# A change to a kernel

A Trainium2 kernel in Tile. Each change is traced through the code before it is run; then its result is given, and at the end why.

## The inputs

From the reference program:

~~~python
D_MODEL = 2048
BATCH = 1
SEQ = 128
DEPTH = 2
DEC_BATCH = 1
DEC_SEQ = 128
PAST_LEN = 128
GRID_W = 64
N_MIXERS = 2
N_HYENA = (DEPTH + 1) // 2
N_RET = DEPTH // 2
D_FF = 4 * D_MODEL
EPS = 1e-6
HYENA_ORDER = 2
FILTER_BANDS = 16
FILTER_EMB = 1 + 2 * FILTER_BANDS
FILTER_WIDTH = 64
DECAY_FAST_PCT = 0.3
DECAY_SLOW_PCT = 1.5
DECAY_TARGET = 1e-2
MIN_DECAY = math.log(DECAY_TARGET) / DECAY_SLOW_PCT
MAX_DECAY = math.log(DECAY_TARGET) / DECAY_FAST_PCT
RET_HEADS = 8
RET_DK = D_MODEL // RET_HEADS
RET_DV = 2 * D_MODEL // RET_HEADS
RET_CHUNK = 128
ROPE_BASE = 10000.0
kernel_name = "hyena_retnet_prefix_dit_step"
~~~

The reference program's inputs, by name, type and shape:

~~~text
x_prompt: float32 [1, 128, 2048]
x_sample: float32 [1, 128, 2048]
state_ret: float32 [1, 1, 2, 8, 256, 512]
c: float32 [1, 2048]
c_ctx: float32 [2048]
w_ada: float32 [2, 2048, 12288]
b_ada: float32 [2, 12288]
norm_g: float32 [2, 2, 2048]
final_g: float32 [2048]
hy_w_in: float32 [1, 2048, 6144]
hy_b_in: float32 [1, 6144]
hy_conv_w: float32 [1, 3, 6144]
hy_conv_b: float32 [1, 6144]
hy_f_w1: float32 [1, 33, 64]
hy_f_b1: float32 [1, 64]
hy_f_w2: float32 [1, 64, 64]
hy_f_b2: float32 [1, 64]
hy_f_w3: float32 [1, 64, 64]
hy_f_b3: float32 [1, 64]
hy_f_freq: float32 [1, 3, 64]
hy_f_wout: float32 [1, 64, 8192]
hy_f_skip: float32 [1, 2, 2048]
hy_w_out: float32 [1, 2048, 2048]
hy_b_out: float32 [1, 2048]
ret_w_qkvg: float32 [1, 2048, 12288]
ret_decay: float32 [1, 2, 8]
ret_gn_g: float32 [1, 4096]
ret_w_o: float32 [1, 4096, 2048]
mlp_w1: float32 [2, 2048, 8192]
mlp_w2: float32 [2, 8192, 2048]
~~~

## The kernel

This version passes the check below. Parts that the changes do not touch are left out, as marked.

~~~python
import math
from collections import deque
from contextlib import ExitStack
import numpy as np
import concourse.bass as bass
import concourse.tile as tile
from concourse import mybir
from concourse._compat import with_exitstack
F32 = mybir.dt.float32
F32R = mybir.dt.float32r
AF = mybir.ActivationFunctionType
ALU = mybir.AluOpType
PSUM = bass.MemoryType.PSUM
P = 128
D = 2048
KT = 16
EPS = 1e-6
# ... lines 18 to 28 stand in the diff
for _name, _cnt in (("b_in", 48), ("taps", 144), ("conv_b", 48), ("b_out", 16), ("norm_g", 64),
                    ("final_g", 16), ("gn_g", 32), ("b_ada", 192), ("c", 32), ("decay", 16), ("t", 1)):
    _COLS[_name] = (_n, _cnt)
    _n += _cnt
NCOL = _n
_HC = {"ident": 0, "ones": 128, "C": 256, "nS": 384, "C1": 512, "S": 640, "Ci": 768, "nSi": 896}
# ... lines 35 to 40 left out
    def tile(self, *a, **k):
        return self.pool.tile(*a, **k)
@with_exitstack
def hybrid_trunk_kernel(ctx: ExitStack, tc, a):
    nc = tc.nc
    V, S, T, G = nc.vector, nc.scalar, nc.tensor, nc.gpsimd
    ctx.enter_context(tc.manual_schedule())
    per = ctx.enter_context(tc.tile_pool(name="per", bufs=1))
    rawp = ctx.enter_context(tc.tile_pool(name="raw", bufs=NRAW))
    splp = ctx.enter_context(tc.tile_pool(name="spl", bufs=LOOK + 1))
# ... lines 51 to 58 stand in the diff
    xT = [per.tile([P, 2, 256], F32, name=f"xT{i}") for i in range(8)]
    def col(name, i, n=1):
        o = _COLS[name][0] + i
        return cols[:, o:o + n]
    def hcm(name):
        o = _HC[name]
        return hc[0][:, o:o + 128] if o < 256 else hc[1][:, o - 256:o - 128]
    def x_of(j):
        return xT[j // 2][:, j % 2, :]
# ... lines 68 to 77 left out
    modT = [per.tile([P, 6, KT, 2], F32, name=f"mod{l}") for l in range(2)]
    Amod = [per.tile([P, 2, KT, 2], F32, name=f"amod{l}") for l in range(2)]
    gbo = per.tile([P, KT, 2], F32, name="gbo")
    plan = []
    loads = []
    sums = deque()
    stream = {"dma": 0, "unit": 0, "live": 0, "look": LOOK}
    raws = {}
    uses = {}
    ready = deque()
    ada_state = {}
    halved = set()
    def key(u):
        if u[0] != "w":
            return u[1:5]
        return (u[1], u[2]) if u[1] in halved else u[1]
    def close_plan():
        seen = set()
        for u in plan:
# ... lines 97 to 100 left out
            if k not in seen:
                seen.add(k)
                if u[0] != "w":
                    src = a["w_ada"][k]
                else:
                    src = a[u[1][0]][u[1][1:]]
                    if u[1] in halved:
                        src = src[:, 1024 * u[2]:1024 * u[2] + 1024]
                loads.append((k, src))
    def dma_more():
        while stream["dma"] < len(loads) and stream["live"] < NRAW:
            k, src = loads[stream["dma"]]
            t = rawp.tile([P, 2048], F32, tag="raw", name="raw")
            nc.sync.dma_start(out=t[:, 0:src.shape[-1]], in_=src)
            raws[k] = t
            stream["dma"] += 1
            stream["live"] += 1
    def used(k):
        uses[k] -= 1
        if uses[k] == 0:
            del raws[k]
            stream["live"] -= 1
            dma_more()
    def ada_finish(l, v, half, ps):
        ks = slice(8 * half, 8 * half + 8)
        tr = nrm.tile([P, 8, 32], F32, tag="adatr", name="adatr")
        V.transpose(out=tr.rearrange("p k m -> p (k m)"), in_=ps)
# ... lines 128 to 142 left out
    def add_bias_out(j):
        x = x_of(j)
        for r in range(2):
            S.activation(out=x[:, r * 128:(r + 1) * 128], in_=x[:, r * 128:(r + 1) * 128], func=AF.Identity,
                         bias=gbo[:, j, r:r + 1], scale=1.0)
    def ada_state_of(u):
# ... lines 149 to 152 left out
        st_ = ada_state[k]
        st_["left"] -= 1
        return st_
    def ada_mm(st_, lhsT, rhs, last):
        if "ps" not in st_:
            st_["ps"] = pside.tile([P, 256], F32, tag="s", name="ada_ps")
# ... lines 159 to 179 left out
    def ada_pe(u):
        st_ = ada_state_of(u)
# ... lines 182 to 186 left out
    def ada_dve(u):
        st_ = ada_state_of(u)
        _, l, v, half, i, k, r = u
        w = raws[u[1:5]].rearrange("p (k c) -> p k c", k=2)
        kt = 2 * i + k
        if "acc" not in st_:
            while sums:
                sums.popleft()()
            st_["acc"] = adap.tile([P, 2, 1024], F32, tag="adaacc", name="adaacc")
        acc = st_["acc"][:, r]
        sc = cact[:, kt, r:r + 1]
# ... lines 198 to 204 left out
    def consume():
        if stream["unit"] >= len(plan):
            return False
        dma_more()
        if plan[stream["unit"]] is None:
            stream["unit"] += 1
            return True
        u = plan[stream["unit"]]
        stream["unit"] += 1
        if u[0] == "ap":
            ada_pe(u)
            return True
# ... lines 217 to 238 stand in the diff
            if callable(more):
                pending.append(more)
    def at(delay, f):
        clock["seq"] += 1
        side.append((clock["step"] + delay, clock["seq"], f))
        side.sort(key=lambda e: e[:2])
    def run_one():
        side.pop(0)[2]()
    def tick():
        clock["step"] += 1
        while side and side[0][0] <= clock["step"]:
# ... lines 250 to 253 left out
    def order(n, n_half, lead=LEAD):
        lead = min(lead, n) if n_half > 1 else 0
        return ([(t, h) for h in range(n_half) for t in range(lead)]
                + [(t, h) for t in range(lead, n) for h in range(n_half)])
    def products(acc, w, x, first, last):
        wh, wl = w
        T.matmul(acc, wh, x[:, 0:256], start=first, stop=False)
        T.matmul(acc, wh, x[:, 256:512], start=False, stop=False)
        T.matmul(acc, wl, x[:, 0:256], start=False, stop=last)
    def next_w():
# ... lines 264 to 272 stand in the diff
                accs[t] = pacc.tile([P, 256], F32, tag="acc", name="acc")
            elif t < FIRST // 2:
                bank = pacc.tile([P, 512], F32, tag="acc", name="acc2")
                clear(bank)
                accs[t], accs[t + FIRST // 2] = bank[:, 0:256], bank[:, 256:512]
                opens[t] = opens[t + FIRST // 2] = False
        def done(t):
            pending.append(lambda ev=evacs[t], acc=accs.pop(t): ev(acc))
        def step(t, hf):
# ... lines 282 to 294 stand in the diff
        def group(hf):
            ws_ = [(t, next_w()) for t in range(LEAD)]
            if hf == 0:
                for t, _ in ws_:
                    open_acc(t)
            for k in range(8):
                for t, (wh, wl) in ws_:
                    products(accs[t], (wh[:, k, :], wl[:, k, :]), act(hf * 8 + k), hf == 0 and k == 0,
                             hf == n_half - 1 and k == 7 and clear is None)
        if first is not None:
            for t, hf in todo[:FIRST]:
                first(t)
# ... lines 307 to 310 left out
            todo = todo[FIRST + LEAD:]
        elif mid is not None:
            todo = todo[LEAD:]
# ... lines 314 to 322 left out
            todo = todo[LEAD:]
        for t, hf in todo:
            step(t, hf)
    def gemm_v(act, ev):
        accs = [pacc.tile([P, 512], F32, tag="acc", name="accv") for _ in range(2)]
        for i in range(8):
            while not ready:
                consume()
            _, wh, wl = ready.popleft()
            wh, wl = (w.rearrange("p (k c) n -> p k (c n)", k=2) for w in (wh, wl))
            for k in range(2):
                x = act(2 * i + k)
                first, last = i == 0 and k == 0, i == 7 and k == 1
                for r in range(2):
                    hi, lo = (x[:, o + r * 128:o + (r + 1) * 128] for o in (0, 256))
# ... lines 338 to 345 left out
    def fill():
        if stream["unit"] < len(plan) and plan[stream["unit"]] is not None and plan[stream["unit"]][0] == "ap":
            consume()
    def top_up():
        while len(ready) < stream["look"] and consume():
            pass
    sq_acc = [None]
    def warm(func):
        t = nrm.tile([P, 1], F32, tag="warm", name="warm")
        S.activation(out=t, in_=eps, func=func)
    def residual(l, vec, j, acc, last):
        x = x_of(j)
        for r in range(2):
# ... lines 359 to 366 stand in the diff
            S.activation(out=sq_acc[0], in_=x_of(0), func=AF.Square)
            return
        sq = nrm.tile([P, 256], F32, tag="sq", name="sq")
        if j == 15:
            V.tensor_tensor(out=sq, in0=x_of(j), in1=x_of(j), op=ALU.mult)
        else:
            S.activation(out=sq, in_=x_of(j), func=AF.Square)
        if j < 15:
            V.tensor_tensor(out=sq_acc[0], in0=sq_acc[0], in1=sq, op=ALU.add)
        else:
            sq_acc.append(sq)
    def rstd_a():
        ps = pside.tile([P, 2], F32, tag="s", name="ms_ps")
# ... lines 380 to 385 left out
        S.activation(out=rt, in_=ps, func=AF.Sqrt, bias=eps)
# ... lines 387 to 398 left out
    def norm_mod(l, h, pool):
# ... lines 400 to 402 left out
        rstd = rstd_b(dg)
        for _ in range(FILL):
            fill()
        tiles = []
        norm_tiles(l, h, rstd, pool, NORM_SEQ[0], tiles)
        def mid():
# ... lines 409 to 461 stand in the diff
        return out + extra[j:] + main[len(main) - tail:]
    def ada(l, vs, n_pe, lead=0):
        out = []
        for half in range(2):
            for v in vs:
                for i in range(8):
                    if (i + 1) * n_pe // 8 > i * n_pe // 8 or (half == 0 and v == vs[0] and i < lead):
                        out.append(("ap", l, v, half, i))
                    else:
                        out += [("ad", l, v, half, i, k, r) for k in range(2) for r in range(2)]
                if n_pe < 8:
                    out += [None] * 4
        return out
    def mlp_plan(l):
        out = []
        for q in range(4):
            out += ws("w1", lambda t, h: (("w1", l, 16 * q + t), h), 16, 2)
            out += ws("w2", lambda t, h: (("w2", l, q, t), h), 16, 2)
        return out
    def wo_plan(g):
        return [("w", ("w_o", g, t // 2), t % 2) for t in range(16)]
    ret_plan = [[], []]
    for h in range(8):
        for lo, n in ((0, 4), (4, 4), (8, 4)):
            if lo == 4:
                ret_plan[h > 2] += [("w", ("w_qkvg", h, 4 + i // 2), i % 2) for i in range(8)]
            else:
                ret_plan[h > 2] += ws("w_qkvg", lambda t, hf: (("w_qkvg", h, lo + t), hf), n, 2)
# ... lines 490 to 498 stand in the diff
            plan += first[n:FIRST + LEAD]
            n = FIRST
        plan.append(u)
# ... lines 502 to 510 stand in the diff
        plan += main[:LEAD if n else 0] + extra[:n] + weave(main[LEAD if n else 0:], extra[n:], 8 if n else 0, tail)
    close_plan()
    lg = per.tile([P, 16], F32, name="lg")
    kdec = per.tile([P, 16], F32, name="kdec")
    def log_decays():
        e = [nrm.tile([P, 16], F32, name=f"lge{i}") for i in range(4)]
        dec = col("decay", 0, 16)
        S.activation(out=e[0], in_=dec, func=AF.Abs)
        S.activation(out=e[0], in_=e[0], func=AF.Exp, scale=-1.0)
        V.tensor_scalar(out=e[1], in0=e[0], scalar1=2.0, scalar2=None, op0=ALU.add)
        V.reciprocal(e[1], e[1])
        V.tensor_tensor(out=e[1], in0=e[1], in1=e[0], op=ALU.mult)
        V.tensor_tensor(out=e[2], in0=e[1], in1=e[1], op=ALU.mult)
# ... lines 524 to 527 left out
        V.tensor_tensor(out=e[3], in0=e[3], in1=e[1], op=ALU.mult)
        V.tensor_scalar(out=e[0], in0=dec, scalar1=0.0, scalar2=None, op0=ALU.min)
        V.scalar_tensor_tensor(out=lg, in0=e[3], scalar=-2.0, in1=e[0], op0=ALU.mult, op1=ALU.add)
        for d in range(2):
            S.activation(out=kdec[:, 8 * d:8 * d + 8], in_=lg[:, 8 * d:8 * d + 8], func=AF.Exp,
                         scale=kcol[:, d:d + 1])
    with ExitStack() as hy:
        up = hy.enter_context(tc.tile_pool(name="hy_u", bufs=8))
# ... lines 536 to 545 left out
        S.dma_start(out=h3[64:65, :], in_=a["fsmall"][0:1, 326:454])
        S.dma_start(out=hc[0], in_=a["hc"][:, 0:256])
# ... lines 548 to 560 left out
        S.activation(out=cact.rearrange("p k r -> p (k r)"), in_=col("c", 0, 32), func=AF.Silu)
# ... lines 562 to 570 left out
        V.tensor_tensor(out=fb[0:64], in0=freq, in1=fbias, op=ALU.mult)
        hcur = [featT]
        def sin_layer(i):
# ... lines 574 to 576 left out
            S.activation(out=arg[0:64], in_=ps[0:64, 0:128], func=AF.Identity, scale=freq[:, i:i + 1],
                         bias=fb[0:64, i:i + 1])
# ... lines 579 to 590 left out
            dst = h3 if i == 2 else fl.tile([P, 128], F32, tag=f"hf{i}", name="hf")
# ... lines 592 to 613 left out
        rs0 = {}
# ... lines 615 to 624 left out
        h0 = []
        es = ExitStack()
        nt = es.enter_context(tc.tile_pool(name="nt0", bufs=4))
# ... lines 628 to 636 left out
        for u in range(16):
# ... lines 638 to 640 left out
            consume()
            if u in (0, 2):
                sin_layer(1 + u // 2)
            if u >= 4 and u % 3 != 1:
                filters()
            if 5 <= u < 9:
                for j in range(4):
                    square(4 * (u - 5) + j)
            if u == 11:
# ... lines 650 to 658 stand in the diff
        def clear_bank(bank):
            T.matmul(bank, row1[0:1, P:], win[0:1, 0:512], start=True, stop=False)
        def ahead(t):
            if 0 < t < FIRST - 2:
                filters()
            if t == FIRST - 2:
                stream["look"] = 1
            if t == FIRST - 1:
                stream["look"] = 0
                end = 32 + FIRST + LEAD
                while stream["unit"] < end:
# ... lines 670 to 680 stand in the diff
            hs.pool = hy.enter_context(tc.tile_pool(name="hy_s", bufs=1))
            for i in range(NPJ):
                t = hs.tile([P, 2, 130], F32, name=f"pj{i}")
                G.memset(t[:, :, 0:1], 0.0)
                G.memset(t[:, :, 129:130], 0.0)
                pjs.append(t)
        hs = _Late()
        NPJ = 6
        pjs = []
        zt = {}
# ... lines 691 to 697 stand in the diff
                         bias=col("b_in", n), scale=1.0)
            dst = xbs[b][:, part, i]
            t0 = hs.tile([P, 2, 128], F32, tag="cv", name="cv", bufs=2)
            S.activation(out=t0, in_=pj[:, :, 1:129], func=AF.Identity, scale=col("taps", 48 + n),
                         bias=col("conv_b", n))
            V.scalar_tensor_tensor(out=t0, in0=pj[:, :, 0:128], scalar=col("taps", n), in1=t0,
                                   op0=ALU.mult, op1=ALU.add)
            V.scalar_tensor_tensor(out=dst, in0=pj[:, :, 2:130], scalar=col("taps", 96 + n), in1=t0,
                                   op0=ALU.mult, op1=ALU.add)
            if part == 0 and i == 1:
                hy_queue(b)
        def hy_queue(b):
            xb = xbs[b]
            st = {"src": xb[:, 0]}
            def tr():
                ps = pside.tile([P, 2, 2, 128], F32, tag="s", name="vt_ps")
# ... lines 714 to 727 stand in the diff
                V.tensor_tensor(out=m[1], in0=ub, in1=kb, op=ALU.mult)
                V.tensor_tensor(out=m[0], in0=m[0], in1=m[1], op=ALU.subtract)
                V.tensor_tensor(out=m[1], in0=ua, in1=kb, op=ALU.mult)
                V.tensor_tensor(out=m[2], in0=ub, in1=ka, op=ALU.mult)
                V.tensor_tensor(out=m[1], in0=m[1], in1=m[2], op=ALU.add)
                st["y"] = (m[0], m[1])
            def inv(o):
                ps = pside.tile([P, 2, 2, 128], F32, tag="s", name="y_ps")
                ya, yb = st["y"]
                for i in range(2):
                    for r in range(2):
                        T.matmul(ps[:, i, r, :], ya[:, r, 128 * i:128 * i + 128], hcm("Ci"), start=True, stop=False)
                        T.matmul(ps[:, i, r, :], yb[:, r, 128 * i:128 * i + 128], hcm("nSi"), start=False, stop=True)
                z = hs.tile([P, 2, 2, 128], F32, tag="z", name="z", bufs=1)
                V.tensor_tensor(out=z, in0=ps, in1=xb[:, 1 + o], op=ALU.mult)
                st["src"] = z
            def fin():
                z = up.tile([P, 2, 512], F32R, tag="u", name="zt")
                src = st["src"].rearrange("p i r t -> p i (r t)")
# ... lines 747 to 769 stand in the diff
            up = es.enter_context(tc.tile_pool(name=f"mlp_u{l}", bufs=9))
            act, mid = norm_mod(l, 1, up)
            ms = es.enter_context(tc.tile_pool(name=f"mlp_s{l}", bufs=2))
            ma = es.enter_context(tc.tile_pool(name=f"mlp_m{l}", bufs=1))
            mT = [ma.tile([P, 2, 256], F32, name=f"mT{i}") for i in range(8)]
            for q in range(4):
                us = {}
                def evac(j, acc):
# ... lines 778 to 780 left out
                    S.activation(out=r, in_=acc, func=AF.Relu)
                    u = ms.tile([P, 256], F32, tag="uu", name="uu")
                    S.activation(out=u, in_=r, func=AF.Square)
                    return split_to(us[j // 2][:, j % 2], u)
                def evac2(j, acc):
                    m = mT[j // 2][:, j % 2]
                    if q == 0:
                        S.copy(m, acc)
# ... lines 789 to 797 stand in the diff
                flush(True)
            drain_side()
    at(40, log_decays)
    mlp(0)
    with ExitStack() as es:
        up = es.enter_context(tc.tile_pool(name="ret_u", bufs=6))
        act, mid = norm_mod(1, 0, up)
        rs = es.enter_context(tc.tile_pool(name="ret_s", bufs=1))
        rc = rs.tile([P, NRK], F32, name="rc")
# ... lines 807 to 812 left out
        def decay_mask(h):
            dt_ = up.tile([P, 1024], F32, tag="u", name="dmt")
            t = [dt_[:, 128 * d:128 * d + 128] for d in range(2)]
            for d in range(2):
                S.activation(out=t[d], in_=rm[:, 128 * d:128 * d + 128], func=AF.Exp,
                             scale=lg[:, 8 * d + h:8 * d + h + 1])
# ... lines 819 to 822 left out
        hd = {}
        yts = {}
        qdec = {}
        def q_decays(h):
            qdec[h] = rs.tile([P, 2, 2, 128], F32, tag="qdec", name="qdec")
            for g in range(2):
                for d in range(2):
                    S.activation(out=qdec[h][:, g, d], in_=rcm("q0" if d == 0 else "q1"), func=AF.Exp,
                                 scale=lg[:, 8 * d + h + g:8 * d + h + g + 1])
        def load_state(h, d):
            t = rs.tile([P, 2, 512], F32, tag="st", name="st")
            nc.gpsimd.dma_start(out=t, in_=a["state"][h, :, d].rearrange("p (q v) -> p q v", q=2))
            hd[h]["state", d] = t
# ... lines 836 to 842 stand in the diff
                S.activation(out=qk[:, 0, j], in_=acc, func=AF.Copy, scale=0.0625)
            else:
# ... lines 845 to 866 stand in the diff
            qk = s["qk"]
            x0, x1 = qk[:, :, 0, 128:256], qk[:, :, 1, 128:256]
            c, sn = (rcm(n).unsqueeze(1).broadcast_to([P, 2, 128]) for n in ("cos", "sin"))
            m = [rs.tile([P, 2, 128], F32, tag=f"rt{i}", name="rt") for i in range(3)]
            V.tensor_tensor(out=m[0], in0=x0, in1=c, op=ALU.mult)
            V.tensor_tensor(out=m[1], in0=x1, in1=sn, op=ALU.mult)
            V.tensor_tensor(out=m[2], in0=x0, in1=sn, op=ALU.mult)
            V.tensor_tensor(out=x0, in0=m[0], in1=m[1], op=ALU.subtract)
            V.tensor_tensor(out=m[1], in0=x1, in1=c, op=ALU.mult)
            V.tensor_tensor(out=x1, in0=m[2], in1=m[1], op=ALU.add)
        def scores(h):
            s = hd[h]
            qk = s["qk"]
            ps = pside.tile([P, 256], F32, tag="s", name="s_ps")
            for r in range(2):
# ... lines 882 to 891 stand in the diff
            for d in range(2):
                V.tensor_tensor(out=qd[:, d], in0=s["qk"][:, 1, :, 128:256],
                                in1=qdec[h - h % 2][:, h % 2, d].unsqueeze(1).broadcast_to([P, 2, 128]), op=ALU.mult)
            s["qd"] = qd
        def ktr(h):
            s = hd[h]
# ... lines 898 to 919 stand in the diff
            for q in range(2):
                T.matmul(s["y", 1], s["qd"][:, d, q, :], s["state", d][:, q, :], start=False, stop=(d == 1 and q == 1))
            if d == 0:
                load_state(h, 1)
            else:
                ystats(h, 1)
        def ystats(h, r):
            s = hd[h]
            if r == 0:
                s["mv"] = rs.tile([P, 2, 2], F32, tag="mv", name="mv", bufs=2)
            bs = rs.tile([P, 6], F32, tag="bs", name="bs", bufs=2)
            V.bn_stats(out=bs, in_=s["y", r])
            V.bn_aggr(out=s["mv"][:, r], in_=bs)
        def ynorm(h):
            s = hd[h]
            mv = s["mv"]
            rv = rs.tile([P, 2], F32, tag="rv", name="rv", bufs=2)
            S.activation(out=rv, in_=mv[:, :, 1], func=AF.Sqrt, bias=eps)
# ... lines 938 to 944 stand in the diff
        def ytr(h, half):
            s = hd[h]
            ps = pside.tile([P, 2, 2, 128], F32, tag="s", name="yt_ps")
            for i in range(2):
                for r in range(2):
                    jv = 2 * half + i
                    T.transpose(ps[:, i, r, :], s["yn"][:, r, 128 * jv:128 * jv + 128], hcm("ident"))
            yt = hp.tile([P, 2, 512], F32R, tag="h", name="yt") if h == 7 else \
                up.tile([P, 2, 512], F32R, tag="u", name="yt")
            for i in range(2):
                jv = 2 * half + i
                o = rs.tile([P, 256], F32, tag=f"rt{i}", name="o")
                V.scalar_tensor_tensor(out=o, in0=ps[:, i].rearrange("p r t -> p (r t)"),
                                       scalar=col("gn_g", 4 * h + jv), in1=s["sg"][:, jv], op0=ALU.mult, op1=ALU.mult)
                S.copy(yt[:, i, 0:256], o)
                at(1, lambda yt=yt, i=i, o=o: V.tensor_tensor(
                    out=yt[:, i, 256:512], in0=o, in1=yt[:, i, 0:256].bitcast(F32), op=ALU.subtract))
            at(1, lambda: yts.update({2 * h + half: yt}))
# ... lines 963 to 979 left out
    with tc.tile_pool(name="fin", bufs=4) as fp:
# ... lines 981 to 985 left out
def _consts():
# ... lines 987 to 998 left out
    inv = (10000.0 ** (-np.arange(64, dtype=np.float32) / np.float32(64))).astype(f)
# ... lines 1000 to 1023 left out
def _pack(i):
# ... lines 1025 to 1053 left out
    w_o = d["ret_w_o"][0].reshape(4, 8, 128, 8, 2, 128).transpose(0, 3, 2, 4, 1, 5).reshape(4, 8, 128, 2048)
    st = d["state_ret"].reshape(2, 8, 128, 2, 512).transpose(1, 2, 0, 3, 4).reshape(8, 128, 2, 1024)
# ... lines 1056 to 1060 left out
        "hy_w_in": _tiles(d["hy_w_in"][0], 16)[0], "hy_w_out": _tiles(d["hy_w_out"][0], 16)[0],
# ... lines 1062 to 1081 left out
~~~

## The check

Each version is built for the chip and then run in the instruction-level simulator with its race detector on. The run must end, and the outputs must be finite and agree with the reference within bounds. A version can fail by a data race, a semaphore race, a deadlock, NaN or inf, wrong values, a read of memory that it has not written, or a refusal by the build. The simulator fills memory that was never written with NaN and refuses most reads of bytes that still belong to an earlier tile. Tile gives a tile its slot at its first write; tiles of one tag take their slots in the order in which the code first writes them, while other ready work may be reordered; a deadlock over slots is found when the kernel is built. The race detector takes semaphore waits and drains, with what follows from them, as order. Queue order serves between TensorE's matmuls and transposes, except in the row-tile case below; on another engine it does not order a compute instruction's write after an earlier compute instruction's read, whatever the distance. It also counts as data races, when nothing orders them, two engines on one PSUM bank and 32-partition quadrant, reads included; two matmuls from different row tiles of one tiling mode into one bank and quadrant; and two Pool instructions in which different Q7 cores both read or both write the same 16 partitions, the cores being counted from each operand's start partition. A wait on an engine's compute instruction covers its earlier compute instructions. Most reads of SBUF or PSUM bytes last written under another tensor's name are refused, padding included.

## Change 1, to the kernel above

~~~diff
--- before.py
+++ after.py
@@ -18,11 +18,29 @@
 LOOK = 3
 NRAW = 5
 LEAD = 3
-FILL = 3
-NORM_SEQ = ("a0 c a1 a2 s c a3 s c w a4 s c a5 s c".split(), "a6 s w w c a7 s c s c s w".split())
-FIRST = 6
-FIRST_AT = 21
-LAST = 3
+OLEAD = 4
+SKIP = 4
+FILL = 6
+NACC = 4
+N_HY = 5
+N_RET = 1
+HY_AT = (2, 4, 7, 9, 11, 13)
+D_SC = 3
+D_KT = 4
+D_Q = 5
+D_N = 2
+D_Y = 4
+D_YI = 7
+D_YN = 10
+D_YT = 12
+N_R34 = 2
+TAIL_RET = 8
+TAIL_HY = 12
+NORM_SEQ = ("M0 M1 A0 C0 M2 A1 C1 S0 M3 A2 C2 S1 M4 A3 C3 S2 W M5 A4 C4 S3 w M6 A5 C5 S4",
+            "W M7 A6 C6 S5 w W A7 C7 S6 w S7 W w")
+FIRST = 8
+FIRST_AT = 20
+LAST = 2
 PI_SAFE = 3.1415925
 _COLS = {}
 _n = 0
@@ -51,8 +69,8 @@
     hp = ctx.enter_context(tc.tile_pool(name="hp", bufs=8))
     nrm = ctx.enter_context(tc.tile_pool(name="nrm", bufs=1))
     adap = ctx.enter_context(tc.tile_pool(name="adap", bufs=1))
-    pacc = ctx.enter_context(tc.tile_pool(name="pacc", bufs=3, space=PSUM))
-    pside = ctx.enter_context(tc.tile_pool(name="pside", bufs=5, space=PSUM))
+    pacc = ctx.enter_context(tc.tile_pool(name="pacc", bufs=NACC, space=PSUM))
+    pside = ctx.enter_context(tc.tile_pool(name="pside", bufs=8 - NACC, space=PSUM))
     cols = per.tile([P, NCOL], F32, name="cols")
     nc.sync.dma_start(out=cols, in_=a["cols"])
     hc = [per.tile([P, 256], F32, name="hc"), None]
@@ -217,22 +235,34 @@
         if u[0] == "ad":
             ada_dve(u)
             return True
+        split_next(u)()
+        return True
+    def split_high():
+        dma_more()
+        u = plan[stream["unit"]]
+        assert u[0] == "w"
+        stream["unit"] += 1
+        return split_next(u)
+    def split_next(u):
         o = 0 if u[1] in halved else 1024 * u[2]
         src = raws[key(u)][:, o:o + 1024]
         wh = splp.tile([P, 8, 128], F32R, tag="wh", name="wh")
         wl = splp.tile([P, 8, 128], F32R, tag="wl", name="wl")
         whf = wh.rearrange("p k c -> p (k c)")
         S.copy(whf, src)
-        V.tensor_tensor(out=wl.rearrange("p k c -> p (k c)"), in0=src, in1=whf.bitcast(F32), op=ALU.subtract)
-        ready.append((u, wh, wl))
-        used(key(u))
-        return True
+        def low():
+            V.tensor_tensor(out=wl.rearrange("p k c -> p (k c)"), in0=src, in1=whf.bitcast(F32), op=ALU.subtract)
+            ready.append((u, wh, wl))
+            used(key(u))
+        return low
     pending = deque()
-    made, high = deque(), deque()
+    slots, lows = {}, deque()
     side = []
     clock = {"step": 0, "seq": 0}
     def flush(every=False):
         n = len(pending)
+        if every:
+            pending.reverse()
         while pending and (n or every):
             n -= 1
             more = pending.popleft()()
@@ -264,9 +294,9 @@
         while not ready:
             consume()
         return ready.popleft()[1:]
-    def gemm(act, n_half, evacs, mid=None, first=None, clear=None):
+    def gemm(act, n_half, evacs, mid=None, first=None, clear=None, lead=LEAD):
         accs, opens = {}, {}
-        todo = order(len(evacs), n_half, FIRST if first else LEAD)
+        todo = order(len(evacs), n_half, FIRST if first else lead)
         def open_acc(t):
             opens.setdefault(t, True)
             if first is None or t >= FIRST:
@@ -282,13 +312,14 @@
             if hf == 0:
                 open_acc(t)
             wh, wl = next_w()
+            waits = clear is not None and t < FIRST // 2
             for k in range(8):
                 products(accs[t], (wh[:, k, :], wl[:, k, :]), act(hf * 8 + k),
-                         hf == 0 and k == 0 and opens[t], hf == n_half - 1 and k == 7)
+                         hf == 0 and k == 0 and opens[t], hf == n_half - 1 and k == 7 and not waits)
             top_up()
             flush()
-            if hf == n_half - 1:
-                if t - FIRST // 2 in accs:
+            if hf == n_half - 1 and not waits:
+                if clear is not None and t < FIRST:
                     done(t - FIRST // 2)
                 done(t)
             tick()
@@ -359,8 +390,7 @@
             V.scalar_tensor_tensor(out=x[:, r * 128:(r + 1) * 128], in0=acc[:, r * 128:(r + 1) * 128],
                                    scalar=modT[l][:, vec, j, r:r + 1], in1=x[:, r * 128:(r + 1) * 128],
                                    op0=ALU.mult, op1=ALU.add)
-        if last:
-            square(j)
+        return (lambda: square(j)) if last else None
     def square(j):
         if j == 0:
             sq_acc[0] = nrm.tile([P, 256], F32, tag="sqacc", name="sqacc")
@@ -409,53 +439,61 @@
             norm_tiles(l, h, rstd, pool, NORM_SEQ[1], tiles)
         return (lambda k: tiles[k // 2][:, k % 2, :]), mid
     def norm_tiles(l, h, rstd, nt, seq, tiles, small=False):
-        def stage_a(i):
-            t = h32 = nt.tile([P, 2, 256], F32, tag="nt", name="nt") if small else \
+        def scale(i):
+            t = nt.tile([P, 2, 256], F32, tag="nt", name="nt") if small else \
                 nt.tile([P, 2, 512], F32, tag="u", name="nt")[:, :, 0:256]
             V.tensor_tensor(out=t, in0=xT[i], in1=rstd.unsqueeze(1).broadcast_to([P, 2, 256]), op=ALU.mult)
-            for k in range(2):
-                kt = 2 * i + k
-                for r in range(2):
-                    sc, sh = Amod[l][:, h, kt, r:r + 1], modT[l][:, 3 * h, kt, r:r + 1]
-                    o, x = h32[:, k, r * 128:(r + 1) * 128], t[:, k, r * 128:(r + 1) * 128]
-                    if (k, r) != (1, 1):
-                        S.activation(out=o, in_=x, func=AF.Identity, scale=sc, bias=sh)
-                    else:
-                        V.tensor_scalar(out=o, in0=x, scalar1=sc, scalar2=sh, op0=ALU.mult, op1=ALU.add)
-            return h32
-        def stage_c(h32):
+            slots[i] = [t]
+            part(i, 1, 1)
+        def part(i, k, r):
+            kt = 2 * i + k
+            sc, sh = Amod[l][:, h, kt, r:r + 1], modT[l][:, 3 * h, kt, r:r + 1]
+            x = slots[i][0][:, k, r * 128:(r + 1) * 128]
+            if (k, r) != (1, 1):
+                S.activation(out=x, in_=x, func=AF.Identity, scale=sc, bias=sh)
+            else:
+                V.tensor_scalar(out=x, in0=x, scalar1=sc, scalar2=sh, op0=ALU.mult, op1=ALU.add)
+        def modulate(i):
+            for k, r in ((0, 0), (0, 1), (1, 0)):
+                part(i, k, r)
+        def high(i):
             ht = hp.tile([P, 2, 512], F32R, tag="h", name="ht")
-            S.copy(ht[:, :, 0:256], h32)
-            return h32, ht
-        def stage_s(h32, ht):
+            S.copy(ht[:, :, 0:256], slots[i][0])
+            slots[i].append(ht)
+        def low(i):
+            h32, ht = slots.pop(i)
             V.tensor_tensor(out=ht[:, :, 256:512], in0=h32, in1=ht[:, :, 0:256].bitcast(F32), op=ALU.subtract)
             tiles.append(ht)
-        for step in seq:
-            if step == "w":
-                consume()
-            elif step[0] == "a":
-                made.append(stage_a(int(step[1])))
-            elif step == "c":
-                high.append(stage_c(made.popleft()))
+        for step in seq.split():
+            if step == "W":
+                lows.append(split_high())
+            elif step == "w":
+                lows.popleft()()
             else:
-                stage_s(*high.popleft())
+                {"M": scale, "A": modulate, "C": high, "S": low}[step[0]](int(step[1]))
+    def three(ps, wh, wl, xh, xl, stop=True):
+        T.matmul(ps, wh, xh, start=True, stop=False)
+        T.matmul(ps, wh, xl, start=False, stop=False)
+        T.matmul(ps, wl, xh, start=False, stop=stop)
     def split_to(dst, src):
         S.copy(dst[:, 0:256], src)
         return lambda: V.tensor_tensor(out=dst[:, 256:512], in0=src, in1=dst[:, 0:256].bitcast(F32), op=ALU.subtract)
     hy_in = []
     for b in range(8):
-        hy_in += [part * 16 + 2 * b + i for part in range(3) for i in range(2)]
-    def ws(name, idx, n, n_half):
-        return [("w",) + idx(t, h) for t, h in order(n, n_half)]
+        hy_in += [(b, part, i) for part in ((1, 0, 2) if b == 1 else range(3)) for i in range(2)]
+    hy_tile = [part * 16 + 2 * b + i for b, part, i in hy_in]
+    def ws(name, idx, n, n_half, lead=LEAD):
+        return [("w",) + idx(t, h) for t, h in order(n, n_half, lead)]
     def full(name, *lead):
         return lambda t, h: ((name,) + lead + (t,), h)
     def weave(main, extra, head=0, tail=0):
         span, m = main[head:len(main) - tail], len(extra)
         out, j = main[:head], 0
-        n, i = sum(u[1][0] != "w_o" for u in span), 0
-        for u in span:
+        free = [u[1][0] != "w_o" and (u[1][0] != "hy_w_out" or u[1][1] >= SKIP) for u in span]
+        n, i = sum(free), 0
+        for u, f in zip(span, free):
             out.append(u)
-            i += u[1][0] != "w_o"
+            i += f
             while j < m and (j + 1) * n <= (i + 1) * m:
                 out.append(extra[j])
                 j += 1
@@ -490,9 +528,10 @@
         if h in (2, 4, 7):
             ret_plan[1] += wo_plan(h // 2 - 1)
     ret_plan[1] += wo_plan(3)
-    halved.update(("hy_w_in", hy_in[t]) for t in range(FIRST))
-    first = [("w", ("hy_w_in", hy_in[t]), h) for t, h in order(48, 2, FIRST)]
+    halved.update(("hy_w_in", hy_tile[t]) for t in range(FIRST))
+    first = [("w", ("hy_w_in", hy_tile[t]), h) for t, h in order(48, 2, FIRST)]
     start = ada(0, (0, 1), 8)
+    halved.update(("hy_w_out", t) for t in range(OLEAD))
     n = 0
     for i, u in enumerate(start):
         if i == len(start) - LAST:
@@ -502,9 +541,9 @@
         while n < min(FIRST, (i - FIRST_AT) // 2 + 2):
             plan.append(first[n])
             n += 1
-    plan += weave(first[FIRST + LEAD:] + ws("hy_w_out", full("hy_w_out"), 16, 2), ada(0, (2, 3, 4), 5), 8, 24)
+    plan += weave(first[FIRST + LEAD:] + ws("hy_w_out", full("hy_w_out"), 16, 2, OLEAD), ada(0, (2, 3, 4), N_HY), 8, TAIL_HY)
     for main, extra, tail in ((mlp_plan(0), ada(0, (5,), 0, FILL) + ada(1, (0, 1), 0), 16),
-                              (ret_plan[0], ada(1, (2,), 4, FILL), 8), (ret_plan[1], ada(1, (3, 4), 0), 16),
+                              (ret_plan[0], ada(1, (2,), N_RET, FILL), TAIL_RET), (ret_plan[1], ada(1, (3, 4), N_R34), 16),
                               (mlp_plan(1), ada(1, (5,), 0, FILL), 48)):
         n = FILL if main is not ret_plan[1] else 0
         halved.update(u[1] for u in main[:LEAD if n else 0])
@@ -650,9 +689,9 @@
                 rs0["d"] = rstd_a()
             if u == 13:
                 rstd0()
-        for st_ in ("a0", "a1 c", "a2 s c", "a3 s c", "s c s"):
-            norm_tiles(0, 0, rs0["r"], nt, st_.split(), h0, True)
-            if st_ not in ("a0", "s c s"):
+        for st_ in ("M0 A0", "M1 C0 A1", "M2 S0 C1 A2", "M3 S1 C2 A3", "S2 C3 S3"):
+            norm_tiles(0, 0, rs0["r"], nt, st_, h0, True)
+            if st_ not in ("M0 A0", "S2 C3 S3"):
                 consume()
                 filters()
         stream["look"] = 2
@@ -670,11 +709,14 @@
                     consume()
                     if end - LAST <= stream["unit"] < end - LAST + 3:
                         filters()
-                norm_tiles(0, 0, rs0["r"], nt, "a4 c a5 a6 s c a7 s c s c s".split(), h0, True)
+                norm_tiles(0, 0, rs0["r"], nt, "M4 M5 A4 C4 M6 A5 C5 S4 M7 A6 C6 S5 A7 C7 S6 S7", h0, True)
                 filters(17)
         def mid0():
             consume()
             stream["look"] = LOOK
+            for k, k1 in (("C", "C1"), ("nS", "S")):
+                S.copy(hcm(k1).bitcast(F32R), hcm(k))
+                V.tensor_tensor(out=hcm(k).bitcast(F32R), in0=hcm(k), in1=hcm(k1), op=ALU.subtract)
             warm(AF.Sqrt)
             es.close()
             fls.close()
@@ -691,7 +733,7 @@
         xbs = {}
         def hy_evac(b, part, i, acc, idx):
             n = part * 16 + 2 * b + i
-            if part == 0 and i == 0:
+            if b not in xbs:
                 xbs[b] = hs.tile([P, 3, 2, 2, 128], F32, tag="xb", name="xb", bufs=2)
             pj = pjs[idx % NPJ]
             S.activation(out=pj[:, :, 1:129], in_=acc.rearrange("p (r t) -> p r t", r=2), func=AF.Identity,
@@ -714,14 +756,17 @@
                 for r in range(2):
                     for i in range(2):
                         T.transpose(ps[:, r, i, :], st["src"][:, i, r, :], hcm("ident"))
-                vt = hs.tile([P, 512], F32, tag="vt", name="vt", bufs=1)
-                S.copy(vt, ps.rearrange("p r i t -> p (r i t)"))
-                st["vt"] = vt
+                src = ps.rearrange("p r i t -> p (r i t)")
+                vh = hs.tile([P, 512], F32R, tag="vt", name="vh", bufs=1)
+                vl = hs.tile([P, 2, 256], F32R, tag="m2", name="vl").rearrange("p r c -> p (r c)")
+                S.copy(vh, src)
+                V.tensor_tensor(out=vl, in0=src, in1=vh.bitcast(F32), op=ALU.subtract)
+                st["v"] = vh, vl
             def fwd(o):
                 ua = pside.tile([P, 2, 256], F32, tag="s", name="ua")
                 ub = pside.tile([P, 2, 256], F32, tag="s", name="ub")
-                T.matmul(ua.rearrange("p r c -> p (r c)"), hcm("C"), st["vt"], start=True, stop=True)
-                T.matmul(ub.rearrange("p r c -> p (r c)"), hcm("nS"), st["vt"], start=True, stop=True)
+                for u, hi, lo in ((ua, "C1", "C"), (ub, "S", "nS")):
+                    three(u.rearrange("p r c -> p (r c)"), hcm(hi).bitcast(F32R), hcm(lo).bitcast(F32R), *st["v"])
                 ka, kb = (spec[b][:, o, s].unsqueeze(1).broadcast_to([P, 2, 256]) for s in range(2))
                 m = [hs.tile([P, 2, 256], F32, tag=f"m{q}", name="m") for q in range(3)]
                 V.tensor_tensor(out=m[0], in0=ua, in1=ka, op=ALU.mult)
@@ -747,23 +792,22 @@
                 S.copy(z[:, :, 0:256], src)
                 V.tensor_tensor(out=z[:, :, 256:512], in0=src, in1=z[:, :, 0:256].bitcast(F32), op=ALU.subtract)
                 zt[b] = z
-            for delay, f in ((2, tr), (3, lambda: fwd(0)), (6, lambda: inv(0)), (8, tr), (9, lambda: fwd(1)),
-                             (12, lambda: (inv(1), fin()))):
-                at(delay, f)
+            late = max(0, hy_end[0] - clock["step"] - HY_AT[0])
+            hy_end[0] = clock["step"] + late + HY_AT[-1]
+            for delay, f in zip(HY_AT, (tr, lambda: fwd(0), lambda: inv(0), tr, lambda: fwd(1), lambda: (inv(1), fin()))):
+                at(late + delay, f)
+        hy_end = [0]
         evs = []
-        for b in range(8):
-            for part in range(3):
-                for i in range(2):
-                    idx = len(evs)
-                    evs.append(lambda acc, b=b, part=part, i=i, idx=idx: hy_evac(b, part, i, acc, idx))
+        for idx, (b, part, i) in enumerate(hy_in):
+            evs.append(lambda acc, b=b, part=part, i=i, idx=idx: hy_evac(b, part, i, acc, idx))
         gemm(lambda k: h0[k // 2][:, k % 2, :], 2, evs, mid0, ahead, clear_bank)
         def out_evac(j, acc):
-            residual(0, 2, j, acc, True)
+            return residual(0, 2, j, acc, True)
         def zact(k):
             while k // 2 not in zt:
                 run_one()
             return zt[k // 2][:, k % 2, :]
-        gemm(zact, 2, [lambda acc, j=j: out_evac(j, acc) for j in range(16)])
+        gemm(zact, 2, [lambda acc, j=j: out_evac(j, acc) for j in range(16)], lead=OLEAD)
         flush(True)
     def mlp(l):
         with ExitStack() as es:
@@ -789,9 +833,12 @@
                     else:
                         V.tensor_tensor(out=m, in0=m, in1=acc, op=ALU.add)
                     if q == 3:
-                        residual(l, 5, j, m, True)
-                        if l == 1:
-                            S.activation(out=x_of(j), in_=x_of(j), func=AF.Copy, scale=col("final_g", j))
+                        sq = residual(l, 5, j, m, True)
+                        def norm_in():
+                            sq()
+                            if l == 1:
+                                S.activation(out=x_of(j), in_=x_of(j), func=AF.Copy, scale=col("final_g", j))
+                        return norm_in
                 gemm(act, 2, [lambda acc, j=j: evac(j, acc) for j in range(16)], mid)
                 mid = None
                 gemm(lambda k: us[k // 2][:, k % 2, :], 2, [lambda acc, j=j: evac2(j, acc) for j in range(16)])
@@ -836,7 +883,6 @@
         def qk_evac(h, j, acc):
             if j == 0:
                 hd[h] = {"qk": rs.tile([P, 2, 2, 256], F32, tag="qk", name="qk"),
-                         "vt": rs.tile([P, 2, 512], F32, tag="vt", name="vt"),
                          "sg": rs.tile([P, 4, 256], F32, tag="sg", name="sg")}
             qk = hd[h]["qk"]
             if j < 2:
@@ -845,22 +891,26 @@
                 S.copy(qk[:, 1, j - 2], acc)
             if j == 3:
                 rotary(hd[h])
-                at(2, lambda: scores(h))
-                at(3, lambda: ktr(h))
-                at(4, lambda: (q_decays(h) if h % 2 == 0 else None, q_scaled(h)))
+                at(D_SC, lambda: scores(h))
+                at(D_KT, lambda: ktr(h))
+                at(D_Q, lambda: (q_decays(h) if h % 2 == 0 else None, q_scaled(h)))
         def v_evac(h, accs):
+            s = hd[h]
+            s["vh"] = rs.tile([P, 2, 512], F32R, tag="vh", name="vh")
+            s["vl"] = rs.tile([P, 2, 512], F32R, tag="vl", name="vl")
             for r in range(2):
-                S.copy(hd[h]["vt"][:, r], accs[r])
+                S.copy(s["vh"][:, r], accs[r])
+                V.tensor_tensor(out=s["vl"][:, r], in0=accs[r], in1=s["vh"][:, r].bitcast(F32), op=ALU.subtract)
             load_state(h, 0)
-            at(2, lambda: newstate(h, 0))
-            at(3, lambda: yout(h, 0))
-            at(4, lambda: newstate(h, 1))
-            at(5, lambda: yout(h, 1))
-            at(6, lambda: yinter(h, 0))
-            at(8, lambda: yinter(h, 1))
-            at(10, lambda: ynorm(h))
-            at(12, lambda: ytr(h, 0))
-            at(14, lambda: ytr(h, 1))
+            at(D_N, lambda: newstate(h, 0))
+            at(D_Y, lambda: yout(h, 0))
+            at(D_N + 2, lambda: newstate(h, 1))
+            at(D_Y + 2, lambda: yout(h, 1))
+            at(D_YI, lambda: yinter(h, 0))
+            at(D_YI + 2, lambda: yinter(h, 1))
+            at(D_YN, lambda: ynorm(h))
+            at(D_YT, lambda: ytr(h, 0))
+            at(D_YT + 2, lambda: ytr(h, 1))
         def g_evac(h, j, acc):
             S.activation(out=hd[h]["sg"][:, j], in_=acc, func=AF.Silu)
         def rotary(s):
@@ -882,10 +932,13 @@
                 for q in range(2):
                     T.matmul(ps[:, r * 128:(r + 1) * 128], qk[:, 0, q, r * 128:(r + 1) * 128],
                              qk[:, 1, q, r * 128:(r + 1) * 128], start=(q == 0), stop=(q == 1))
-            sd = rs.tile([P, 2, 128], F32, tag="sd", name="sd")
+            sd = rs.tile([P, 2, 128], F32, tag="rt0", name="sd")
             V.tensor_tensor(out=sd, in0=ps.rearrange("p (r i) -> p r i", r=2),
                             in1=dm[:, h].unsqueeze(1).broadcast_to([P, 2, 128]), op=ALU.mult)
-            s["sd"] = sd
+            s["sdh"] = rs.tile([P, 2, 128], F32R, tag="sdh", name="sdh")
+            s["sdl"] = rs.tile([P, 2, 128], F32R, tag="sdl", name="sdl")
+            S.copy(s["sdh"], sd)
+            V.tensor_tensor(out=s["sdl"], in0=sd, in1=s["sdh"].bitcast(F32), op=ALU.subtract)
         def q_scaled(h):
             s = hd[h]
             qd = rs.tile([P, 2, 2, 128], F32, tag="qd", name="qd")
@@ -898,22 +951,26 @@
             ps = pside.tile([P, 256], F32, tag="s", name="kt_ps")
             for q in range(2):
                 T.transpose(ps[:, 128 * q:128 * q + 128], s["qk"][:, 0, q, 0:128], hcm("ident"))
-            kd = rs.tile([P, 2, 256], F32, tag="kd", name="kd")
+            s["kdh"] = rs.tile([P, 2, 256], F32R, tag="kdh", name="kdh")
+            s["kdl"] = rs.tile([P, 2, 256], F32R, tag="kdl", name="kdl")
             for d in range(2):
-                S.activation(out=kd[:, d], in_=ps, func=AF.Copy, scale=kdec[:, 8 * d + h:8 * d + h + 1])
-            s["kd"] = kd
+                kc = kdec[:, 8 * d + h:8 * d + h + 1]
+                S.activation(out=s["kdh"][:, d], in_=ps, func=AF.Copy, scale=kc)
+                V.scalar_tensor_tensor(out=s["kdl"][:, d], in0=ps, scalar=kc, in1=s["kdh"][:, d].bitcast(F32),
+                                       op0=ALU.mult, op1=ALU.subtract)
         def newstate(h, d):
             s = hd[h]
             for q in range(2):
                 ps = pside.tile([P, 512], F32, tag="s", name="ns_ps")
-                T.matmul(ps, s["kd"][:, d, 128 * q:128 * q + 128], s["vt"][:, 0, :], start=True, stop=True)
+                kh, kl = (s[n][:, d, 128 * q:128 * q + 128] for n in ("kdh", "kdl"))
+                three(ps, kh, kl, s["vh"][:, 0, :], s["vl"][:, 0, :])
                 so = rs.tile([P, 512], F32, tag="so", name="so", bufs=2)
                 S.copy(so, ps)
                 S.dma_start(out=a["new_state"][h, d, q], in_=so)
         def yout(h, r):
             s = hd[h]
             s["y", r] = pside.tile([P, 512], F32, tag="s", name="y_ps")
-            T.matmul(s["y", r], s["sd"][:, r, :], s["vt"][:, r, :], start=True, stop=(r == 0))
+            three(s["y", r], s["sdh"][:, r, :], s["sdl"][:, r, :], s["vh"][:, r, :], s["vl"][:, r, :], r == 0)
             ystats(h, r) if r == 0 else None
         def yinter(h, d):
             s = hd[h]
@@ -938,7 +995,7 @@
             V.reciprocal(rv, rv)
             mr = rs.tile([P, 2], F32, tag="mr", name="mr", bufs=2)
             V.scalar_tensor_tensor(out=mr, in0=mv[:, :, 0], scalar=-1.0, in1=rv, op0=ALU.mult, op1=ALU.mult)
-            s["yn"] = rs.tile([P, 2, 512], F32, tag="yn", name="yn")
+            s["yn"] = rs.tile([P, 2, 512], F32R, tag="vl", name="yn").bitcast(F32)
             for r in range(2):
                 S.activation(out=s["yn"][:, r], in_=s["y", r], func=AF.Identity, scale=rv[:, r:r + 1],
                              bias=mr[:, r:r + 1])
~~~

### Trace

1. The diff, hunk by hunk.
 - Constants: OLEAD, SKIP, delays; FIRST 6→8, LAST 3→2, FILL 3→6, NACC=4.
 - PSUM pools: pacc 3→4 banks, pside 5→4.
 - Weight split: `split_high`, `low`; tags wh, wl; raws.
 - `flush(True)` reverses pending.
 - `gemm`: `lead`, `waits`, sharing of banks for t<4.
 - `residual` returns the square as a deferred call.
 - `norm_tiles`: in place, M/A/C/S steps; `three`.
 - `hy_in` order (block 1 is 1,0,2), `weave` skip, halved `hy_w_out`.
 - `mid0` rewrites C, nS, C1, S in `hc[1]`.
 - Hyena: tags vt, m2, xb; the `HY_AT` delays with `hy_end`.
 - `mlp` last evac deferred.
 - Retention: tags vh, vl, sdh, sdl, kdh, kdl, rt0; yn takes tag vl.

2. PSUM total: 4 + (8-4) = 8 banks, each tile at most 2 KiB. It fits.

3. First gemm, FIRST=8, LEAD=3. `order(48, 2, 8)` gives (0..7,0), (0..7,1), then 8 upwards. Four banks hold accs t and t+4. `group(1)` takes t=0..2; `todo[11:]` begins at (3,1). Is t=3 evacuated too early, with t=7 still accumulating? `waits = clear is not None and t < FIRST // 2` is true for t=3, so there is no stop and no `done`. At t=4..7, `done(t - 4)` and `done(t)` follow. Closed.

4. Plan length. `start` is 32 "ap" units. The weights go in at i=18,20,...,28 (six), and at i=30 `first[6:11]` is added. The total is 43, and `end = 32 + 8 + 3 = 43`. At `ahead(7)`, seven weights are consumed and eleven split, so ready holds 4; `splp` has LOOK+1=4. It fits exactly.

5. `split_high` asserts a weight. After the six fills, `weave(..., 8)` leaves eight plain weights, and the sequences hold 1+3 W and 1+3 w. Ready: 3+1=4, `group(0)` takes 3, then 1+3=4. Closed.

6. `hy_w_out` leads with four tiles: four accs in four banks. The last `hy_w_in` evac is issued in the flush of (0,0), before (1,0) opens its acc. Halving gives keys (tile, half), and `o` becomes 0. Gate v=2, half 1 is extras 63..83; with 89 free units and 126 extras, it is placed by span index 59, inside `hy_w_in`. Closed.

7. Fourier constants. `S.copy(hcm(k1).bitcast(F32R), hcm(k))` writes rounded C into C1, then V leaves C-C1 in C. `fwd` uses ("C1","C") and ("S","nS") as high and low. Writers and names match. The filter lines that read the old C1 are left out; `filters(17)` is called before `mid0`.

8. Retention tags. The last yn read is ytr at +14; g and the next qk make 16 steps before the next `v_evac`, so vl is free in code order. The delayed read of `o` (rt0) is at +15, before the next rotary after +16. y0 and y1 hold two of four side banks, the ada tile one, leaving one to work. No cycle is seen. Space: added vh 4, vl 4, sdh and sdl 2, kdh and kdl 4 KiB; removed vt 4, sd 1, kd 2, yn 4: growth 3 KiB. The pool total cannot be formed from the printed lines.

9. Deferred squares. At the last step of the two-half gemms, square 14 has run in the flush of (15,1), and pending holds evac 15 alone. There the reversal does not reorder it; square 15 follows. Closed.

10. Hyena tags vt and m2. `late` puts the next block's `tr` no earlier than the former block's final step, and the side list sorts by step and then sequence. vl in m2 is read by `fwd`'s matmuls before V first writes `m[2]`. Closed.

11. Tag xb has `bufs=2`. Three blocks must never be live at once. `xbs[0]` is last read by `inv(1)` of block 0, `V.tensor_tensor(out=z, in0=ps, in1=xb[:, 1 + o], ...)`, at delay `HY_AT[-1]` = 13. `xbs[1]` is first written by evac 6. `xbs[2]` is first written by evac 12, since `hy_in[12]` = (2,0,0). Does evac 12 come after `inv(1)` of block 0?

12. Count of ticks. In `step`, `flush()` precedes `done`, and `tick()` is last. Evac 1 is appended at the end of (5,1) and runs in the flush of (6,1), clock S; `hy_end` is 0, so `late` is 0 and `inv(1)` is due at S+13. Ticks after: (6,1) S+1, (7,1) S+2, (8,0) S+3, (8,1) S+4, (9,1) S+6, (10,1) S+8, (11,1) S+10, (12,0) S+11, (12,1) S+12, (13,0) S+13. Evac 12 is appended at the end of (12,1) and runs in the flush of (13,0), at clock S+12. `inv(1)` runs in the tick that ends (13,0). Evac 12 is therefore first by one step.

13. Was it so before? With FIRST=6, queue 0 ran in the flush of (5,1), and evac 12 in (13,0), fifteen ticks later, against delay 12. The old code had room of three steps; the new one lacks one.

14. What follows. Evac 12 ends with V's `scalar_tensor_tensor(out=dst...)`, the first write of `xbs[2]`. Both slots belong to blocks 0 and 1. Block 0's slot is freed only by the multiply in `inv(1)`, which is also on V and stands later in the code. Block 1 ends later still: its queue is at S+6, `late` is 13-6-2=5, its last step S+24. With V's order as written under `tc.manual_schedule()`, the write waits for an instruction behind it on the same engine. If V's ready work could be reordered past the blocked write, `inv(1)` would go ahead and the cycle would open; the name of the context speaks against that, but its code is not printed.

15. Other blocks. `xbs[3]`: evac 18 in the flush of (19,0), clock S+24; block 1's last step ran in the tick to S+24, just before. `xbs[4]`: clock S+36 against S+35. Only block 0 fails, because FIRST=8 bunches its evacs against later ones.

16. Weighing. The arithmetic, banks, plan and names close. The one fault is the third xb tile, written one step before the first is released, V waiting on its own later instruction. The forecast is a slot deadlock found at the build; the doubt is how much freedom the manual schedule leaves.

Verdict before the run: it deadlocks (chance of passing: 42 in 100).

### Result

The version deadlocked.

~~~text
DeadlockException: Deadlock detected!
Tile xb_1909 (needed by I-1914, InstTensorScalarPtr from kernel.py::747) is waiting for a slot of tag 'xb' (without tag= or offset=, a tile's tag is its name) of pool 'hy_s' (bufs=2); all of that tag's slots are held by xb_1350, xb_1434.
Tile raw_2015 (needed by I-2016, InstDMACopy from kernel.py::132) is waiting for a slot of tag 'raw' (without tag= or offset=, a tile's tag is its name) of pool 'raw' (bufs=5); all of that tag's slots are held by raw_1785, raw_1901, raw_1907, raw_1970, raw_2009.
If the tiles on a line above must be live at the same time, raise bufs= for their tag or give some of them another tag.
  line 1133, in kernel: with tile.TileContext(nc) as tc:
~~~

## Trying a fix

Step 12 of the trace found this: xb_1909, wanted by I-1914, is `xbs[2]`, while xb_1350 and xb_1434 are `xbs[0]` and `xbs[1]`. The `raw` line likely follows from the stalled V. Delay 12 supplies the missing step without space for a third slot.

~~~diff
--- before.py
+++ after.py
@@ -25,5 +25,5 @@
 N_HY = 5
 N_RET = 1
-HY_AT = (2, 4, 7, 9, 11, 13)
+HY_AT = (2, 4, 7, 9, 11, 12)
 D_SC = 3
 D_KT = 4
~~~

`inv(1)` of block 0 now runs in the tick to S+12, before the flush that holds evac 12. Block 1 ends at S+22 against evac 18 at S+24, block 2 at S+32 against S+36, and later blocks have more room. Part 2 of each block is evacuated before its `inv(1)`, and `fwd(1)` still precedes it. No space is added. The doubt is a second fault in the retention tags, the unseen pool totals or the left-out lines. Chance of passing: 70 in 100.

The patched version was refused by the build.

~~~text
DOES NOT COMPILE: [INTERNAL_ERROR] [NCC_INLA001] Unhandled exception with message: === BIR verification failed ===
Reason: Instruction output is consumed by FP32r matmult I-1523 but is not rounded to FP32r
Instruction: I-134
Opcode: DMACopy
Instruction Source: (DMACopy: I-134)Source Kernel "kernel:"File "kernel.py",line 594
Output index: 0
Argument AP:
Access Pattern: [[768,128],[1,768]]
Offset: 0
Memory Location: {hc1_115}@SB<0,193056>(128x3072)#Internal DebugInfo: <hc1_115||[128, 768]>
[cut]
~~~

### A second try, on top of the first

The first fault is gone: the build gets past slots, and a second fault that it hid shows. The verifier names DMA I-134, which writes all 768 columns of hc1_115, whose bytes FP32r matmul I-1523 likely reads. In `fwd` the operands are `hcm(hi).bitcast(F32R)` and `hcm(lo).bitcast(F32R)`. `mid0` does rewrite C, nS, C1 and S with F32R outputs, but into the tile that the DMA filled in plain fp32, and that DMA still counts as a producer. The change's in-place rewrite set this off. One repair is to give the rounded parts a tile that only rounding instructions write. That tile needs 2 KiB, and columns 0 to 511 of `hc[1]`, 2 KiB, are then idle, so `z` (also 2 KiB, one slot) moves there. The other printed F32R operands of the new `three` calls have F32R tiles of their own. The message is cut after its memory location.

~~~diff
--- before.py
+++ after.py
@@ -715,11 +715,12 @@
             consume()
             stream["look"] = LOOK
-            for k, k1 in (("C", "C1"), ("nS", "S")):
-                S.copy(hcm(k1).bitcast(F32R), hcm(k))
-                V.tensor_tensor(out=hcm(k).bitcast(F32R), in0=hcm(k), in1=hcm(k1), op=ALU.subtract)
             warm(AF.Sqrt)
             es.close()
             fls.close()
             hs.pool = hy.enter_context(tc.tile_pool(name="hy_s", bufs=1))
+            dft.append(hs.tile([P, 4, 128], F32R, name="dft"))
+            for q, k in enumerate(("C", "nS")):
+                S.copy(dft[0][:, q], hcm(k))
+                V.tensor_tensor(out=dft[0][:, 2 + q], in0=hcm(k), in1=dft[0][:, q].bitcast(F32), op=ALU.subtract)
             for i in range(NPJ):
                 t = hs.tile([P, 2, 130], F32, name=f"pj{i}")
@@ -730,4 +731,5 @@
         NPJ = 6
         pjs = []
+        dft = []
         zt = {}
         xbs = {}
@@ -766,6 +768,6 @@
                 ua = pside.tile([P, 2, 256], F32, tag="s", name="ua")
                 ub = pside.tile([P, 2, 256], F32, tag="s", name="ub")
-                for u, hi, lo in ((ua, "C1", "C"), (ub, "S", "nS")):
-                    three(u.rearrange("p r c -> p (r c)"), hcm(hi).bitcast(F32R), hcm(lo).bitcast(F32R), *st["v"])
+                for q, u in enumerate((ua, ub)):
+                    three(u.rearrange("p r c -> p (r c)"), dft[0][:, q], dft[0][:, 2 + q], *st["v"])
                 ka, kb = (spec[b][:, o, s].unsqueeze(1).broadcast_to([P, 2, 256]) for s in range(2))
                 m = [hs.tile([P, 2, 256], F32, tag=f"m{q}", name="m") for q in range(3)]
@@ -784,5 +786,5 @@
                         T.matmul(ps[:, i, r, :], ya[:, r, 128 * i:128 * i + 128], hcm("Ci"), start=True, stop=False)
                         T.matmul(ps[:, i, r, :], yb[:, r, 128 * i:128 * i + 128], hcm("nSi"), start=False, stop=True)
-                z = hs.tile([P, 2, 2, 128], F32, tag="z", name="z", bufs=1)
+                z = hc[1][:, 0:512].rearrange("p (i r t) -> p i r t", i=2, r=2)
                 V.tensor_tensor(out=z, in0=ps, in1=xb[:, 1 + o], op=ALU.mult)
                 st["src"] = z
~~~

Every writer of `dft` now rounds to F32R, and no F32R matmul reads `hc[1]`. The tile adds 2 KiB to `hy_s` and the removed `z` gives back 2 KiB. Ci and nSi lie from column 512 on, clear of `z`, and Tile orders each rewrite of `z` after its readers. The risks are a left-out reader of the old constants after `mid0`, the two-name `rearrange`, or a further fault in retention. These weigh less than the argument for the fix. Chance of passing: 73 in 100.

The patched version passed the check.

The pass confirms both parts: delay 12 releases the first `xb` slot in time, and `dft` meets the FP32r rule. The patch cures both faults for the check (it was not run on a chip) and keeps the split products. It gives up one step between `fwd(1)` and `inv(1)`. That columns 0 to 511 of `hc[1]` are idle after `mid0` rested on left-out filter lines; `z` there was not run alone. For the second fault the patch answers the build's rule rather than a wrong value: by the printed lines, `mid0` had already rewritten with F32R outputs every column that `fwd` read, and `dft` holds the same high and low parts.

## Why change 1 failed

The third `xb` tile can get a slot only once the last read of one of the first two is done. For block 0 that read is the multiply in `inv(1)`, which stands behind the third tile's first write on V. The order of first writes within a tag would not by itself hold the multiply back; the deadlock fits V keeping its code order under `tc.manual_schedule()`. Before the change, queue 0 started earlier against block 2's first evac and its last delay was 12, which left room.

The second fault has its own rule, which the verifier's message gives: an output that an FP32r matmul consumes has to be rounded to FP32r. A later rounded rewrite of the same columns did not free the DMA into that tile from it. Before the change, `fwd` read these constants in plain fp32 matmuls, so the rule did not bear on them.

On a chip. The build stops while the instructions are being ordered, so no program exists and nothing reaches a chip.

The trace in hindsight. The forecast was right about the deadlock. Steps 11 to 13 decided it, and they recount. Step 14 left open how far V may reorder under `tc.manual_schedule()`; the result fits the reading that `inv(1)` did not pass the blocked write. Step 16 held one fault to be the only one. The first try's run showed a second: step 7 checked the writers and names of the Fourier constants, but not whether the tile's DMA may feed an FP32r matmul. Step 8 could not form the space total; the patched version adds `dft` and drops `z`, 2 KiB each, and its build fitted. The counts of step 15 recount for the delays of the change.

To carry over. When a change moves the step at which a delayed chain is queued or lengthens its delays, count, per block, the clock of the next first write of a tag with few slots against the clock of the last read that frees one, above all for the first blocks, whose evacuations are bunched. When it turns a matmul to FP32r, list every writer of the tiles it reads, the first DMA included, even where a rounding instruction rewrites them later.
